# A change to a kernel

A Trainium2 kernel in raw Bass. Each change is traced through the code before it is run; then its result is given, and at the end why.

## The inputs

From the reference program:

~~~python
D_MODEL = 2048
BATCH = 1
SEQ = 256
DEPTH = 1
HEAD_DIM = 64
N_HEADS_SWA = 16
N_KV_SWA = 2
N_HEADS_FOX = 16
WINDOW = 128
BLOCK = 128
D_FF = 5632
CONV_WIDTH = 3
EPS = 1e-6
D_SWA = N_HEADS_SWA * HEAD_DIM
D_KV_SWA = N_KV_SWA * HEAD_DIM
D_FOX = N_HEADS_FOX * HEAD_DIM
D_MIX = D_SWA + D_FOX
D_IN = D_SWA + 2 * D_KV_SWA + 3 * D_FOX + N_HEADS_FOX
HEAD_DIM_2 = 128
DIL_PATTERNS = ((128, 1), (512, 4), (2048, 16))
A_HEADS_PER_GROUP = 4
A_HEADS = A_HEADS_PER_GROUP * len(DIL_PATTERNS)
A_OUT = A_HEADS_PER_GROUP * HEAD_DIM_2
B_HEADS = 8
B_WIDTH = B_HEADS * HEAD_DIM_2
MOBA_BLOCK = 256
MOBA_TOPK = 3
MOBA_CHUNK = 32
N_HEADS_TOTAL = A_HEADS + B_HEADS
N_BUCKETS = 32
MAX_DISTANCE = 2048
D_FF_2 = 4 * D_MODEL
SCALE = HEAD_DIM_2 ** -0.5
A_QKV = 3 * A_HEADS * HEAD_DIM_2
B_QKV = 3 * B_WIDTH
IN_WIDTH = A_QKV + B_QKV + 2 * D_MODEL
_drawn_inputs = setup_inputs
def setup_inputs(seed=0):
    out = dict(first_inputs(seed))
    for name, value in second_inputs(seed + 1).items():
        if name != "x":
            out[name + "_2"] = value
    return out
def setup_inputs(seed=0):
    import zlib
    import numpy as np
    out = dict(_drawn_inputs(seed))
    spreads = {}
    factors = {'conv_b': 3.313,
     'g_mix_2': 8.0,
     'q_norm_a_2': 8.0,
     'k_norm_a_2': 8.0,
     'q_norm_b_2': 8.0,
     'k_norm_b_2': 8.0,
     'g_mlp_2': 4.324}
    for name, (base, spread) in spreads.items():
        noise = np.random.default_rng([zlib.crc32(name.encode()), seed]).standard_normal(out[name].shape)
        drawn = base * np.exp(spread * noise) if base else spread * noise
        out[name] = __import__('jax').numpy.asarray(drawn.astype(out[name].dtype))
    for name, factor in factors.items():
        out[name] = (out[name] * factor).astype(out[name].dtype)
    return out
~~~

## The kernel

This version passes the check below. Parts that the changes do not touch are left out, as marked.

~~~python
from contextlib import ExitStack
import numpy as np
import concourse.bass as bass
from concourse import mybir
F32 = mybir.dt.float32
F32R = mybir.dt.float32r
ALU = mybir.AluOpType
ACT = mybir.ActivationFunctionType
AX = mybir.AxisListType
P = 128
T = 256
D = 2048
KT = D // P
EPS = 1e-6
# ... lines 15 to 17 left out
N_SWA = 16
N_KV = 2
N_FOX = 16
# ... lines 21 to 45 left out
HEADS_IT = 5
# ... lines 47 to 148 left out
        before = self.start[p - 1] // self.blocks + AHEAD if p else AHEAD - 1
        return range(before + 1, until + 1)
def make_stages():
# ... lines 152 to 157 left out
    for c, n in enumerate(CHUNKS1):
# ... lines 159 to 167 left out
class Chain:
    def __init__(self, eng, sem, per, index):
        self.eng, self.sem, self.per, self.base, self.n = eng, sem, per, index * per, 0
    def __call__(self, ins):
        ins.then_inc(self.sem, 1)
        self.n += 1
        self.eng.wait_ge(self.sem, self.base + self.n)
    def end(self):
        assert self.n == self.per, (self.n, self.per)
def build(nc, dram, out):
# ... lines 178 to 185 left out
    with ctx:
        def sb(name, shape, dt=F32):
            return ctx.enter_context(nc.sbuf_tensor(name, shape, dt))
        def sem(name):
            return ctx.enter_context(nc.semaphore(name))
# ... lines 191 to 211 left out
        ms = sb("ms", [P, 8])
        rs = sb("rs", [P, 8])
# ... lines 214 to 217 left out
        eps = sb("eps", [P, 1])
# ... lines 219 to 238 left out
        def in2_acc(g, h):
            return ((SB[2], SB[3]), G)[g % 2][h]
# ... lines 241 to 244 left out
        def token_banks(it):
            return (SB[2], SB[3]) if it % 2 == 0 else (SB[0], SB[4])
# ... lines 247 to 256 left out
        def mix_banks(p):
            return ((G[0], G[1]), (SB[2], SB[3]), (SB[0], SB[4]), (SB[1], MB))[p]
        def mix_steps(k):
            return [due for f in range(MIX_PARTS[2]) if mix_block(f)[0] == k for due in mix_due(f)]
        def gate(p, half):
            return heads[:, (2 * p + half) * 512:(2 * p + half + 1) * 512]
        def in2_scores(g):
            return SB[0] if g % 2 == 0 else SB[4]
        TURN_A = (0, 4, 1)
        def turn_bank(it, s):
            return SB[TURN_A[s]] if s < 3 else in2_scores(5 * it + s)
        upbf = upb[:, :, :].rearrange("p a t -> p (a t)")
        decay = [upbf[:, i * 384:(i + 1) * 384] for i in range(2)]
        def hb(i, n=T):
            return heads[:, i * T:i * T + n]
        q_swa, q_fox, k_fox, k_swa = (hb(i) for i in range(4))
        b_fox = hb(6)
        forget = hb(4, 2 * T)
        bias_swa = [hb(7), hb(8)]
        qk = [hb(2 * s, 2 * T) for s in range(5)]
        ub = [heads[:, i * 258:(i + 1) * 258] for i in range(4)]
        cv = [heads[:, 4 * 258 + i * T:4 * 258 + (i + 1) * T] for i in range(4)]
        yT = y[:, :, :].rearrange("p (h k) t -> p h (k t)", h=2)
        yflat = y[:, :, :].rearrange("p k t -> p (k t)")
        probs = [yflat[:, s * 384:(s + 1) * 384] for s in range(5)]
        probsT = [yflat[:, (5 + s) * 384:(6 + s) * 384] for s in range(5)]
        ident = cs[:, CS["ident"]:CS["ident"] + P]
        ones = cs[:, CS["ones"]:CS["ones"] + P]
        triu = cs[:, CS["triu"]:CS["triu"] + P]
        def cst(name, n=1):
            return cs[:, CS[name]:CS[name] + n]
        def par(name, k=0, n=1):
            o = PV[name]
            if isinstance(k, int):
                return pv[:, o + k:o + k + n]
            return pv[:, bass.ds(k + o, n)]
        G = [ctx.enter_context(nc.psum_tensor(f"G{i}", [P, 512], F32)) for i in range(2)]
        SB = [ctx.enter_context(nc.psum_tensor(f"SB{i}", [P, 512], F32)) for i in range(5)]
        MB = ctx.enter_context(nc.psum_tensor("MB", [P, 512], F32))
        landed = [sem(f"landed{i}") for i in range(RAW_SLOTS)]
        landed8 = [sem(f"landed_in2_{i}") for i in range(8)]
        hi_done, lo_done = sem("hi_done"), sem("lo_done")
        unit_used = sem("unit_used")
        mt_done = sem("mt_done")
        tmp_done = sem("tmp_done")
        summed = sem("summed")
        ev_done = sem("ev_done")
        gains_in, const_in, masks_in = sem("gains_in"), sem("const_in"), sem("masks_in")
        x_in = [sem(f"x_in{j}") for j in range(4)]
        bias_in = [sem(f"bias_in{i}") for i in range(5)]
        prep = sem("prep")
        rows_in_sb, rows_out, rows_ps = sem("rows_in_sb"), sem("rows_out"), sem("rows_ps")
        bias_used = sem("bias_used")
# ... lines 310 to 315 stand in the diff
        t_mm, t_copy, o_mm, o_sq, o_acc, og_done = (
            sem(f"att1_{n}") for n in ("turned", "copied", "outputs", "squares", "added", "gained"))
        pos_done, v_mm, v_copy = sem("pos_done"), sem("v_turned"), sem("v_copied")
        smax_c, pre_c = sem("maxima_step"), sem("sink_added")
        z_c, lf_mm, lf_copy, c_mm, c_done = (sem(f"forget_{n}") for n in ("step", "turned", "copied", "summed", "ready"))
        forget_out, forget_in = sem("forget_rows_out"), sem("forget_rows_in")
        maxima2, exps2, recips2, probs2, turned2, copied2, outputs2, join2 = (
            sem(f"att2_{n}") for n in ("maxima", "exps", "recips", "probs", "turned", "copied", "outputs", "join"))
        scores2 = sem("att2_scores")
        copied2_third = sem("att2_third_copied")
        hn_sq, hn_mm, hn_ms, hn_pow, hn_done, hn_k = (
            sem(f"head_norm_{n}") for n in ("sq", "turned", "ms", "pow", "done", "keys"))
        y_step, sqy, sqa, yg = sem("y_step"), sem("y_squared"), sem("squares_added"), sem("y_gained")
        u_scaled, conv_step, gelu_done, u_used, u_done = (
            sem(f"hidden_{n}") for n in ("scaled", "conv", "gelu", "product", "copied"))
        r_done = sem("relu_squared")
        sig_done, mix_c, mixed_done = sem("sigmoid_done"), sem("gated"), sem("mixed_done")
        mix_half, mix_turned = sem("mix_first_half"), sem("mix_turned")
        x_added, res_dve, x_done = (sem(f"x_{n}") for n in ("added", "residual", "done"))
        stored = sem("stored")
        back_mm, back_added = sem("turned_back"), sem("added_back")
        low_mm, low_step = sem("low_products"), sem("low_scaled")
        NORM_BEFORE = {"up1_0": (3,), "in2": (5,)}
        NORM_IN = {"pre": 0, "up1_0": 4, "in2": 6, "up2_0": 7}
        GAIN = {0: "pre_mix", 1: "pre_ffn", 2: "g_mix2", 4: "g_mlp2"}
        FILL = {"pre": 0, "up1_0": 1, "in2": 2, "out2": 3, "up2_0": 4}
        ACC_DONE = {0: (nfold, 5), 4: (nfold, 10), 6: (nfold, 15), 1: (o_acc, 15), 2: (o_acc, 16),
                    3: (sqa, KT - 1), 5: (sqa, 2 * (KT - 1)), 7: (sqa, 3 * (KT - 1))}
        FILL_IN = {3: (3, 1, 4), 5: (3, 1, 4)}
        ATTENTION_TILES = 16 + A_SLOTS + B_HEADS
        GROUP = {"A": (0, (0, 1, 2)), "3": (1, (3,)), "4": (2, (4,))}
        ST_NOW = [None, None, None, None]
        def tile_of(tensor, i):
            if isinstance(i, int):
                return tensor[:, i, :]
            return tensor[:, bass.ds(i, 1), :].rearrange("p a t -> p (a t)")
        def splits_when(st, it, p, last):
            if isinstance(it, int) and (st.name, it) in (("out2", 0), ("up1_0", 1)):
                return "after"
            if isinstance(it, int) and (st.name, it, p) == ("in1", 0, 2):
                return "after"
            if isinstance(it, int) and it == 0 and st.name == "out1":
                return "after"
            return "after" if is_wide(st, it) and p == WIDE[st.name] - 1 or st.name == "pre" and p else "before"
        APART = ("out1", f"dn1_{len(CHUNKS1) - 1}", "out2", f"dn2_{F2T // KT - 1}")
        def apart(st, p, last):
            return last and p == st.nm - 1 and st.name in APART
        def input_of(st, p):
            on_a = st.name == "out1" or st.name[:3] in ("dn1", "up2")
            return aS if on_a else hS
        def is_wide(st, it):
            return st.wide and isinstance(it, int) and it == 0
        def accumulator(st, it, p):
            if st.name == "pre" and p == 2:
                return SB[2]
            if is_wide(st, it) and st.name == "up1_0":
                return (G[st.bank(0)], G[st.bank(1)], SB[2], SB[3])[p]
            if is_wide(st, it):
                return (G[st.bank(0)], SB[2], SB[3], G[st.bank(1)])[p]
# ... lines 375 to 385 left out
        def scaled(eng, chain, a, b):
            tiles = slice(a, b)
            r = SB[1][:, 0:T].unsqueeze(1).to_broadcast([P, b - a, T])
            chain(eng.tensor_tensor(y[:, tiles, :], y[:, tiles, :], r, ALU.mult))
# ... lines 390 to 392 left out
        COPIED = {n: i + 1 for i, n in enumerate((0, 1, 2, 4, 6, 7))}
# ... lines 394 to 396 left out
        def product(eng, st, name, it):
# ... lines 398 to 405 left out
            eng.tensor_tensor(o, cv[p - 1], cv[p], ALU.mult).then_inc(u_used, 1)
# ... lines 407 to 454 left out
        for _c, _n in enumerate(CHUNKS1):
# ... lines 456 to 496 left out
        def _(sp):
# ... lines 498 to 546 left out
            for st in stages:
# ... lines 548 to 552 left out
                def one(it):
                    for k in range(1 if st.name == "pre" else 0, st.units):
                        if st.name == "in2":
                            turn, at = divmod(k, 3 * HEADS_IT)
                            if at == (5 if turn else 0):
                                if turn:
                                    sp.wait_ge(bias_used, 5 * (turn - 1) + 3)
                                load_bands(turn, range(3))
                            if at == 11:
                                if turn:
                                    sp.wait_ge(bias_used, 5 * turn)
                                load_bands(turn, range(3, 5))
# ... lines 565 to 585 left out
        for c, n in enumerate(CHUNKS1):
# ... lines 587 to 593 left out
        NORMS = [("x", D), (0, N_SWA * HD1), (1, N_FOX * HD1), (0, D), ("x", D), (0, D), ("x", D), (0, D)]
# ... lines 595 to 597 left out
        def _(pe):
            def mm(o, w, m, start, stop):
                return pe.matmul(o, w, m, start=start, stop=stop, skip_group_check=False)
            def idle_work(n):
                for _ in range(n):
                    mm(SB[3][:, 0:T], ident, cs[:, 0:T], True, True)
# ... lines 604 to 716 left out
            def turn_mixed(it, halves):
                for m in range(4):
                    for half in halves:
                        o = m % 2 * T + half * P
                        end = pe.transpose((SB[0], SB[4])[m // 2][:, o:o + P], gate(0, half)[:, m * P:(m + 1) * P], ident)
# ... lines 722 to 902 left out
            def norm_sums(n):
                src, _ = NORMS[n]
# ... lines 905 to 910 left out
                for c in range(2):
                    total = y[:, 0, c * P:(c + 1) * P] if src == "x" else acc[:, src, c * P:(c + 1) * P]
                    end = mm(SB[4 * c][:, 0:1], total, ones[:, 0:1], True, not split_sum)
                    if c == 0 and n in (3, 5):
                        end.then_inc(unit_used, 1)
                if split_sum:
# ... lines 917 to 919 left out
                    for c in range(2):
                        end = mm(SB[4 * c][:, 0:1], sq2[:, c * P:(c + 1) * P], ones[:, 0:1], False, True)
                end.then_inc(nsum, 1)
                if n in FILL_IN:
                    idle_work(FILL_IN[n][1])
            def norm_spread(n):
                pe.wait_ge(npow, n + 1)
# ... lines 927 to 930 left out
                for c in range(2):
                    end = mm(SB[1][:, c * P:(c + 1) * P], rs[:, c:c + 1].to_broadcast([P, P]), ident, True, True)
# ... lines 933 to 935 left out
            def scores(b, it):
# ... lines 937 to 941 left out
                for par_ in range(2):
                    at = slice(64 * par_, 64 * par_ + 64)
                    bank = SB[2 * b + par_]
# ... lines 945 to 947 left out
            def turn(bank, pr):
# ... lines 949 to 951 left out
            def step(name, it):
# ... lines 953 to 961 left out
                elif name == "P2":
                    pe.wait_ge(z_c, 6)
                    pe.wait_ge(rows_in_sb, 1)
                    for c in range(2):
                        end = pe.transpose(SB[4][:, c * P:(c + 1) * P], sq[:, T + c * P:T + (c + 1) * P], ident)
                    end.then_inc(lf_mm, 1)
                elif name == "P3":
                    pe.wait_ge(lf_copy, 1)
                    mm(SB[4][:, 0:P], og[:, 0, 0:P], triu, True, True)
                    mm(SB[4][:, P:T], og[:, 0, 0:P], ones, True, False)
                    mm(SB[4][:, P:T], og[:, 0, P:T], triu, False, True).then_inc(c_mm, 1)
                elif name in ("S0", "S1") and ST_NOW[0] == "in1":
                    scores(int(name[1]), it)
                elif name == "V":
# ... lines 976 to 978 left out
                    for c in range(2):
                        end = pe.transpose(SB[4][:, c * P:(c + 1) * P], vT[:, c * P:(c + 1) * P], ident)
                    end.then_inc(v_mm, 1)
                elif name in ("T0", "T1"):
                    b = int(name[1])
                    pe.wait_ge(s_norm, 2 * it + b + 1)
                    for s in (2 * b, 2 * b + 1):
                        end = turn(SB[s], probs[s])
# ... lines 987 to 1000 left out
                elif name[0] == "B":
# ... lines 1002 to 1014 left out
                    for c in range(4):
                        bank, at = (SB[1], in2_scores(h))[c // 2], c % 2 * P
# ... lines 1017 to 1026 left out
                elif name[0] == "T":
                    b, ss = GROUP[name[1]]
                    pe.wait_ge(probs2, 3 * it + b + 1)
                    for s in ss:
                        end = turn(turn_bank(it, s), probs[s])
# ... lines 1032 to 1044 left out
            for _ in range(9):
                mm(SB[3][:, 0:T], pv[:, 0:P], pv[:, 0:T], True, True)
            for st in stages:
# ... lines 1048 to 1050 left out
                if st.name == "in1":
                    pe.wait_ge(masks_in, 32)
                    mm(SB[4][0:A_HEADS + B_HEADS, 0:N_DIST], tab[0:N_BUCKETS + 4, 0:A_HEADS + B_HEADS],
# ... lines 1054 to 1062 left out
        def _(act):
# ... lines 1064 to 1112 left out
            def mtile(st, it, p, last):
# ... lines 1114 to 1125 left out
                if last and p == 0 and st.next and st.next.name in NORM_BEFORE:
                    act.activation(warm[:, :], eps[:, 0:1], ACT.Sqrt)
# ... lines 1128 to 1137 left out
                scale = HD1 ** -0.5 if st.name == "in1" and p < 2 else 1.0
                act.activation(tmp[:, st.bank(p), :], accumulator(st, it, p)[:, T:], ACT.Copy, scale=scale).then_inc(tmp_done, 1)
# ... lines 1140 to 1142 left out
                if st.name == "pre" and p == 2:
# ... lines 1144 to 1146 left out
                    act.activation(sq2[:, :], sq2[:, :], ACT.Ln, bias=1.0).then_inc(z_c, 1)
            def exps(slots, nms_):
                for s, m in zip(slots, nms_):
                    for n, cols in ((0, slice(0, P)), (1, slice(P, P + T))):
                        end = act.activation(probs[s][:, cols], probs[s][:, cols], ACT.Exp, bias=nm[:, m, n:n + 1],
                                             accum_out=den[:, s, n:n + 1])
                return end
            def scales(slots, nms_):
                for s, m in zip(slots, nms_):
                    for n, cols in ((0, slice(0, P)), (1, slice(P, P + T))):
                        end = act.activation(probs[s][:, cols], probs[s][:, cols], ACT.Copy, scale=rden[:, m, n:n + 1])
                return end
            def step(name, it):
                if name[:6] == "spread":
                    spread(int(name[6]))
                elif name[0] == "Y":
# ... lines 1163 to 1175 left out
                    if stage != "out2":
                        act.activation(tile_of(y, m), tile_of(y, m), ACT.Copy,
                                       scale=par("post_mix" if stage == "out1" else "post_ffn", m)).then_inc(yg, 1)
                elif name[0] == "H":
# ... lines 1180 to 1184 left out
                    act.activation(tile_of(aS, m)[:, 0:T], tile_of(x, m), ACT.Copy, scale=par("g_mlp2", m)).then_inc(h_hi, 1)
# ... lines 1186 to 1196 left out
                elif name == "V":
                    act.wait_ge(v_mm, it + 2)
                    act.activation(vN[:, 1, :, :].rearrange("p a b -> p (a b)"), SB[4][:, 0:T], ACT.Copy).then_inc(v_copy, 1)
                elif ST_NOW[1] == "in1" and name[0] == "S":
# ... lines 1201 to 1203 left out
                    if b == 0:
                        for j in range(2):
                            act.activation(esk[:, j, :], nm[:, j, :], ACT.Exp, bias=par("sinks", 8 * j + it))
# ... lines 1207 to 1218 left out
                    act.activation(sq2[:, :], MB[:, 0:T], ACT.Square).then_inc(o_sq, 1)
                elif name[0] == "G":
                    p = int(name[1])
                    c = int(ST_NOW[1][4])
                    i = 2 * sum(CHUNKS1[:c]) + it * 4 + p
                    act.wait_ge(conv_step, 3 * i + 3)
                    act.activation(cv[p], cv[p], ACT.Gelu_apprx_tanh).then_inc(gelu_done, 1)
                elif name == "Q":
                    act.wait_ge(mt_done, ST["in2"].g(0, it) + 1)
                    if it == 0:
                        act.wait_ge(npow, 7)
                    else:
                        act.wait_ge(hn_ms, it)
                    unread = [sq2[:, :], vT[:, :], acc[:, 1, :]]
                    for c, h, part in in2_parts(it):
                        if part == 2:
                            continue
                        square = unread.pop()
                        for half in range(2):
                            junk = square[:, half * P:(half + 1) * P]
                            at = in2_column(h, part, half)
                            end = act.activation(junk, in2_acc(it, half)[:, c * P:(c + 1) * P], ACT.Square,
                                                 scale=rs[:, half:half + 1], accum_out=ssq[:, at:at + 1])
                    end.then_inc(hn_sq, 1)
                    for c, h, part in in2_parts(it):
                        if part < 2:
                            continue
                        for half in range(2):
                            end = act.activation(vN[:, h % HEADS_IT, half, :], in2_acc(it, half)[:, c * P:(c + 1) * P], ACT.Copy,
                                                 scale=rs[:, half:half + 1])
                    end.then_inc(tmp_done, 1)
                elif name[0] == "B":
                    s = int(name[1])
                    act.wait_ge(hn_mm, 5 * it + s + 1)
                    act.activation(qk[s][:, T:], in2_scores(5 * it + s)[:, 0:T], ACT.Copy, scale=par("ka" if s < 3 else "kb")).then_inc(hn_k, 1)
                elif name in ("S2", "S3", "S4"):
                    b, ss = GROUP["A" if name == "S2" else name[1]]
                    act.wait_ge(maxima2, 3 * it + b + 1)
                    exps(ss, [ss[0]] * len(ss)).then_inc(exps2, 1)
                elif name[0] == "D":
                    b, ss = GROUP[name[1]]
                    act.wait_ge(recips2, 3 * it + b + 1)
                    scales(ss, [ss[0]] * len(ss)).then_inc(probs2, 1)
                elif name == "TA":
                    act.wait_ge(turned2, 3 * it + 1)
                    act.activation(probsT[2], turn_bank(it, 2)[:, 0:384], ACT.Copy).then_inc(copied2_third, 1)
                elif name[0] == "O":
                    b, ss = GROUP[name[1]]
                    act.wait_ge(outputs2, 3 * it + b + 1)
                    act.activation(tile_of(aS, it if b == 0 else A_SLOTS + 2 * it + b - 1)[:, 0:T], MB[:, 0:T],
                                   ACT.Copy).then_inc(a_hi, 1)
# ... lines 1270 to 1278 stand in the diff
                act.activation(rsb[:, src if n in (1, 2) else 0, :], SB[1][:, 0:T], ACT.Copy).then_inc(ncopy, 1)
            def fill_x(f, n):
                def leading(j):
                    for t in range(4 * j, 4 * j + 4):
                        wait_x(act, n, t)
                        act.activation(hS[:, t, 0:T], x[:, t, :], ACT.Copy, scale=par(GAIN[f], t)).then_inc(h_hi, 1)
                def squares(j):
                    act.activation(y[:, 4 * j:4 * j + 4, :], x[:, 4 * j:4 * j + 4, :], ACT.Square).then_inc(nsq, 1)
                if f == 0:
                    act.wait_ge(gains_in, 16)
                    for j in range(4):
                        if j >= 2:
                            split(stages[0], 0, 0, (j - 2,))
                        leading(j)
                    split(stages[0], 0, 1)
                    squares(0)
                    squares(1)
                    split(stages[0], 0, 2)
                    squares(2)
                    squares(3)
                else:
                    for j in range(4):
                        leading(j)
                        squares(j)
            def mix_stage(st):
                for it in range(st.iters):
                    last = it == st.iters - 1
                    for k in range(st.units):
                        if it == 0:
                            ST_NOW[1] = "in2"
                            for name, of in mix_steps(k):
                                step(name, of)
                            ST_NOW[1] = st.name
                        look_ahead(st, it, k)
                        if it and k == 1:
                            act.wait_ge(mix_turned, it)
                            for pair in range(2):
                                t = 4 * (it - 1) + 2 * pair
                                act.activation(y[:, t:t + 2, :], (SB[0], SB[4])[pair][:, :].rearrange("p (m t) -> p m t", m=2),
                                               ACT.Copy).then_inc(mixed_done, 2)
                        if k in (4, 8):
                            p = k // 4 - 1
                            act.wait_ge(mt_done, st.g(it, p) + 1)
                            for half in range(2):
                                end = act.activation(gate(p, half), mix_banks(p)[half][:, :], ACT.Sigmoid,
                                                     scale=rs[:, half:half + 1])
                            end.then_inc(sig_done, 1)
                        if last and k == 8:
                            act.wait_ge(mixed_done, MIX_KEPT)
                            for t in range(0, MIX_KEPT, 4):
                                act.activation(hS[:, t:t + 4, 0:T], y[:, t:t + 4, :], ACT.Copy).then_inc(h_hi, 4)
                act.wait_ge(mix_turned, st.iters)
                for pair in range(2):
                    t = MIX_KEPT + 2 * pair
                    act.activation(hS[:, t:t + 2, 0:T], (SB[0], SB[4])[pair][:, :].rearrange("p (m t) -> p m t", m=2),
                                   ACT.Copy).then_inc(h_hi, 2)
            act.wait_ge(half_set, 2)
            act.activation(warm[:, :], nhalf[:, 0:1], ACT.Copy)
            for st in stages:
# ... lines 1338 to 1344 left out
                if st.name == "in1":
                    act.wait_ge(rows_ps, 1)
                    act.activation(bias5[0:A_HEADS + B_HEADS, :, :].rearrange("h a b -> h (a b)")[:, 0:N_DIST],
                                   SB[4][0:A_HEADS + B_HEADS, 0:N_DIST], ACT.Copy).then_inc(rows_in_sb, 1)
# ... lines 1349 to 1356 left out
        def _(dve):
# ... lines 1358 to 1439 left out
            def read_apart(st, it, p):
# ... lines 1441 to 1443 left out
                if st.name == "out1":
                    m = it * 4 + p // 2
                    dve.tensor_tensor(low, low, rsb[:, 1, :], ALU.mult).then_inc(low_step, 1)
# ... lines 1447 to 1449 left out
                    dve.tensor_tensor(og[:, 1, :], high, rsb[:, 1, :], ALU.mult).then_inc(ev_done, 1)
# ... lines 1451 to 1475 left out
            def read_out(st, it, p):
# ... lines 1477 to 1482 left out
                def times_rms(dest):
# ... lines 1484 to 1486 left out
                    dve.tensor_tensor(dest, dest, rsb[:, 0, :], ALU.mult).then_inc(ev_done, 1)
# ... lines 1488 to 1493 left out
                if name == "pre":
                    if p < 2:
                        scaled_to((k_swa, vT[:, :])[p])
                    else:
# ... lines 1498 to 1503 left out
                        dve.scalar_tensor_tensor(sq2[:, :], z, -1.0, z, ALU.mult, ALU.min).then_inc(z_c, 1)
# ... lines 1505 to 1507 left out
                        dve.tensor_scalar(lf, lf, cst("sgn"), None, ALU.mult).then_inc(z_c, 1)
                elif name == "in1":
                    if p < 2:
                        dve.scalar_tensor_tensor((q_swa, q_fox)[p], A, HD1 ** -0.5, B, ALU.mult, ALU.add).then_inc(summed, 1)
# ... lines 1512 to 1514 left out
                elif name == "out1":
# ... lines 1516 to 1519 left out
                    c = Chain(dve, y_step, 3, m)
# ... lines 1521 to 1523 left out
                    c(dve.tensor_tensor(half, half, rsb[:, p % 2, :], ALU.mult))
# ... lines 1525 to 1548 left out
                elif name[:3] == "up2":
                    scaled_to(ub[p][:, 0:T])
                    self_wait()
                    dve.scalar_tensor_tensor(cv[p], ub[p][:, 0:T], 0.0, ub[p][:, 0:T], ALU.max, ALU.mult).then_inc(r_done, 1)
# ... lines 1553 to 1559 left out
            def step(name, it):
# ... lines 1561 to 1571 left out
                elif name == "L2":
                    dve.wait_ge(lf_mm, 1)
                    dve.tensor_copy(og[:, 0, :], SB[4][:, 0:T]).then_inc(lf_copy, 1)
                elif name == "L3":
                    dve.wait_ge(c_mm, 1)
                    dve.tensor_scalar(b_fox, SB[4][:, 0:T], cst("mB"), cst("cB"), ALU.mult, ALU.add).then_inc(c_done, 1)
                elif st == "in1" and name == "R0":
                    for half in range(2):
                        o = CS["slope"] + 8 * half
                        col = cs[:, o + it:o + it + 1] if isinstance(it, int) else cs[:, bass.ds(it + o, 1)]
                        end = dve.scalar_tensor_tensor(bias_swa[half], cst("dist", T), col, cst("window", T),
                                                       ALU.mult, ALU.add)
# ... lines 1584 to 1591 left out
                elif st == "in1" and name[0] == "S":
# ... lines 1593 to 1597 left out
                    c = Chain(dve, smax_c, 1, q)
                    for par_ in range(2):
                        m = bias_swa[par_] if b == 0 else decay[par_]
                        parts = (m[:, P:T], m[:, 0:T]) if b == 0 else (m[:, 0:P], m[:, P:P + T])
                        end = logits(2 * b + par_, parts, SB[2 * b + par_])
                    c(end)
                    c.end()
                    for s in (2 * b, 2 * b + 1):
                        if b == 0:
                            k = 8 * s + it
                            ns = nsink[:, k:k + 1] if isinstance(k, int) else nsink[:, bass.ds(k, 1)]
                            end = dve.tensor_scalar(nm[:, s, :], mx[:, s, :], -1.0, ns, ALU.mult, ALU.min)
                        else:
                            end = dve.tensor_scalar(nm[:, s, :], mx[:, s, :], -1.0, None, ALU.mult)
                    end.then_inc(s_nm, 1)
                elif st == "in1" and name[0] == "E":
# ... lines 1614 to 1622 left out
                    dve.reciprocal(rden[:, ss, :], src[:, ss, :]).then_inc(s_rden, 1)
                elif name in ("T0", "T1"):
                    b = int(name[1])
                    dve.wait_ge(t_mm, 2 * it + b + 1)
                    dve.tensor_copy(probsT[2 * b], SB[2 * b][:, 0:384])
                    dve.tensor_copy(probsT[2 * b + 1], SB[2 * b + 1][:, 0:384]).then_inc(t_copy, 1)
                elif name in ("O0", "O1"):
# ... lines 1630 to 1632 left out
                    dve.tensor_scalar(og[:, b, :], MB[:, 0:T], par("grp", 8 * b + it), None, ALU.mult).then_inc(og_done, 1)
# ... lines 1634 to 1641 left out
                elif name[0] == "F" and st[:3] == "up1":
# ... lines 1643 to 1646 left out
                    c = Chain(dve, conv_step, 3, i)
# ... lines 1648 to 1653 left out
                    c(dve.tensor_scalar(cv[p], ub[p][:, 0:T], w(0), w(3), ALU.mult, ALU.add))
                    c(dve.scalar_tensor_tensor(cv[p], ub[p][:, 1:1 + T], w(1), cv[p], ALU.mult, ALU.add))
                    c(dve.scalar_tensor_tensor(cv[p], ub[p][:, 2:2 + T], w(2), cv[p], ALU.mult, ALU.add))
# ... lines 1657 to 1663 left out
                elif name == "Q":
                    columns = in2_columns(it)
                    dve.wait_ge(hn_sq, it + 1)
                    dve.tensor_scalar(ms5[:, columns], ssq[:, columns], 1.0 / HD2, EPS, ALU.mult, ALU.add).then_inc(hn_ms, 1)
                elif name == "R":
                    dve.wait_ge(hn_pow, it + 1)
                    dve.wait_ge(tmp_done, ST["in2"].t(0, it) + 1)
                    for c, h, part in in2_parts(it):
# ... lines 1672 to 1675 left out
                        for half in range(2):
                            to = (2 * part + half) * P
                            at = in2_column(h, part, half)
                            end = dve.tensor_scalar(in2_normed(h)[:, to:to + P], in2_acc(it, half)[:, c * P:(c + 1) * P],
                                                    rs[:, half:half + 1], rs5[:, at:at + 1], ALU.mult, ALU.mult)
                    end.then_inc(ev_done, 1)
                elif name[0] == "B":
                    s = int(name[1])
                    dve.wait_ge(hn_mm, 5 * it + s + 1)
                    dve.tensor_scalar(qk[s][:, 0:T], SB[1][:, 0:T], gqs[:, 0:1] if s < 3 else gqs[:, 1:2], None,
                                      ALU.mult).then_inc(hn_done, 1)
                elif name[0] == "S":
                    s = int(name[1])
                    h = 5 * it + s
                    dve.wait_ge(scores2, h + 1)
                    dve.wait_ge(bias_in[s], 16 * it + 16)
                    carry_waits(s)
                    logits(s, (bias5[:, s, ::-1][:, P:T], bias5[:, s, ::-1][:, 0:T]), in2_scores(h)).then_inc(bias_used, 1)
                    if s >= 2:
                        b, ss = GROUP["A" if s == 2 else str(s)]
                        q = 3 * it + b
                        dve.wait_ge(bias_used, h + 1)
                        src = mx[:, s, :]
                        if s == 2:
                            dve.tensor_reduce(mjoin[:, :], mx[:, 0:3, :].rearrange("p s n -> p n s"), AX.X, ALU.max).then_inc(join2, 1)
                            dve.wait_ge(join2, 2 * it + 1)
                            src = mjoin[:, :]
                        dve.tensor_scalar(nm[:, ss[0], :], src, -1.0, None, ALU.mult).then_inc(maxima2, 1)
                elif st == "in2" and name[0] == "D":
                    b, ss = GROUP[name[1]]
                    q = 3 * it + b
                    dve.wait_ge(exps2, q + 1)
                    src = den[:, ss[0], :]
                    if b == 0:
                        dve.tensor_reduce(dsum[:, 0, :], den[:, 0:3, :].rearrange("p s n -> p n s"), AX.X, ALU.add).then_inc(join2, 1)
                        dve.wait_ge(join2, 2 * it + 2)
                        src = dsum[:, 0, :]
                    dve.reciprocal(rden[:, ss[0], :], src).then_inc(recips2, 1)
                elif name[0] == "T":
                    b, ss = GROUP[name[1]]
                    dve.wait_ge(turned2, 3 * it + b + 1)
                    for s in ss[:2]:
                        end = dve.tensor_copy(probsT[s], turn_bank(it, s)[:, 0:384])
                    end.then_inc(copied2, 1)
                elif name[0] == "O":
                    b, ss = GROUP[name[1]]
                    q = 3 * it + b
                    dst = tile_of(aS, it if b == 0 else A_SLOTS + 2 * it + b - 1)
                    dve.wait_ge(a_hi, KT + q + 1)
                    dve.tensor_tensor(dst[:, T:], MB[:, 0:T], dst[:, 0:T].bitcast(F32), ALU.subtract).then_inc(a_ready, 1)
            def norm(n):
                _, width = NORMS[n]
                dve.wait_ge(nsum, n + 1)
# ... lines 1729 to 1734 stand in the diff
                                         ALU.mult, ALU.subtract).then_inc(h_ready, 1)
            def fill_x(f, n):
                if n:
                    dve.wait_ge(nbc, n)
                    dve.wait_ge(yg, KT * (n // 2 - 1))
                    c = Chain(dve, res_dve, RES_STEPS, n // 2 - 2)
                    done = 0
                    for a, b in RESIDUAL:
                        scaled(dve, c, a, b)
                        for t in range(done, a):
                            low_part(hS[:, t, :], t, f)
                        done = a
                        residual(dve, c, a, b)
                        if n == 4 and a == 4:
                            split(ST["up1_0"], 0, AHEAD, (1,))
                        if n == 6 and a in (6, 8):
                            split(ST["in2"], 0, AHEAD, (a // 2 - 1,))
                    for t in range(done, KT):
                        low_part(hS[:, t, :], t, f)
                    c.end()
                    return
                for j in range(4):
                    if j >= 2:
                        split(stages[0], 0, 0, (j - 2,))
                    for t in range(4 * j, 4 * j + 4):
                        low_part(hS[:, t, :], t, f)
            def mix_stage(st):
                def gated(p, half):
                    return dve.tensor_tensor(gate(p, half), gate(p, half), mix_banks(2 + p)[half][:, :], ALU.mult)
                def joined(a, b):
                    return dve.tensor_tensor(heads[:, a * 512:b * 512], heads[:, a * 512:b * 512],
                                             heads[:, (2 + a) * 512:(2 + b) * 512], ALU.add)
                for it in range(st.iters):
                    last = it == st.iters - 1
                    for k in range(st.units):
                        if it == 0:
                            ST_NOW[2] = "in2"
                            for name, of in mix_steps(k):
                                step(name, of)
                            ST_NOW[2] = st.name
                        if last and k == 10:
                            dve.wait_ge(mix_half, 1)
                            dve.wait_ge(sig_done, 2 * it + 2)
                            gated(1, 0).then_inc(mix_c, 1)
                            dve.wait_ge(mix_c, it + 1)
                            dve.wait_ge(ev_done, st.g(it, 2) + 1)
                            joined(0, 1).then_inc(mix_c, 1)
                        if not (last and k == 11):
                            look_ahead(st, it, k)
                        if last and k == 8:
                            dve.wait_ge(mt_done, st.g(it, 1) + 1)
                            for t in range(0, MIX_KEPT, 4):
                                dve.wait_ge(h_hi, KT * FILL["out2"] + t + 4)
                                dve.tensor_tensor(hS[:, t:t + 4, T:], y[:, t:t + 4, :], hS[:, t:t + 4, 0:T].bitcast(F32),
                                                  ALU.subtract).then_inc(h_ready, 4)
                        if k == 9:
                            dve.wait_ge(mt_done, st.g(it, 2) + 1)
                            dve.wait_ge(sig_done, 2 * it + 1)
                            gated(0, 0)
                            gated(0, 1).then_inc(ev_done, 3)
                        if k == 11:
                            dve.wait_ge(mt_done, st.g(it, 3) + 1)
                            dve.wait_ge(sig_done, 2 * it + 2)
                            if not last:
                                gated(1, 0)
                            gated(1, 1).then_inc(ev_done, 1)
                            dve.wait_ge(ev_done, st.g(it, 3) + 1)
                            joined(1 if last else 0, 2).then_inc(mix_c, 1)
                for pair in range(2):
                    t = MIX_KEPT + 2 * pair
                    dve.wait_ge(h_hi, KT * FILL["out2"] + t + 2)
                    dve.tensor_tensor(hS[:, t:t + 2, T:], (SB[0], SB[4])[pair][:, :].rearrange("p (m t) -> p m t", m=2),
                                      hS[:, t:t + 2, 0:T].bitcast(F32), ALU.subtract).then_inc(h_ready, 2)
                look_ahead(st, st.iters - 1, st.units - 1)
            dve.wait_ge(gains_in, 16)
            dve.tensor_scalar(nsink[:, :], par("sinks", 0, N_SWA), -1.0, None, ALU.mult)
            dve.tensor_scalar(gqs[:, 0:1], par("qa"), HD2 ** -0.5, None, ALU.mult)
            dve.tensor_scalar(gqs[:, 1:2], par("qb"), HD2 ** -0.5, None, ALU.mult)
            dve.memset(acc[:, :, :], 0.0).then_inc(prep, 1)
            dve.wait_ge(prep, 1)
            n_memset = 1
# ... lines 1816 to 1823 stand in the diff
                    n = NORM_IN[st.name]
                    fill_x(FILL[st.name], n)
                    if st.name == "pre":
                        split(st, 0, 1)
                        fold(dve, n, 0, 1)
                        split(st, 0, 2)
                        fold(dve, n, 1, 5)
                    if st.name == "in2":
                        look_ahead(st, 0, 1)
                        look_ahead(st, 0, 2)
                    if st.name == "up1_0":
                        fold(dve, n, 0, 3)
                        split(st, 0, AHEAD + 1)
                    elif st.name == "in2":
                        fold(dve, n, 0, 5)
                if st.name == "out1":
                    n_memset += 1
                if st.name in (last1, "out2"):
                    dve.wait_ge(nsum, {last1: 4, "out2": 6}[st.name])
                    n_memset += 1
                    dve.memset(acc[:, 0, :], 0.0).then_inc(prep, 1)
                    dve.wait_ge(prep, n_memset)
                if st.name == "up1_0":
                    for i in range(4):
                        end = dve.memset(ub[i][:, 0:2], 0.0)
                    n_memset += 1
                    end.then_inc(prep, 1)
                    dve.wait_ge(prep, n_memset)
                ST_NOW[2] = st.name
                if st.name == "in2":
                    in2_stage(st)
                elif st.name == "mix2":
                    mix_stage(st)
                else:
                    run_stage(dve, st, step, mtile)
# ... lines 1859 to 1865 stand in the diff
            def power(n):
                pool.wait_ge(nms, n + 1)
                pool.tensor_tensor(rs[:, 0:2], ms[:, 0:2], nhalf[:, 0:2], ALU.pow).then_inc(npow, 1)
            def step(name, it):
                st = ST_NOW[3]
                if name[0] == "Y":
                    before = {"out1": 0, last1: 1, "out2": 2}[st]
                    if isinstance(it, int) and it == 3 and name == "Y3":
                        return
                    i = it * 4 + (int(name[1]) + KT * before)
                    pool.wait_ge(sqy, i + 1)
                    if w0(i - before):
                        pool.wait_ge(sqa, i - before)
                    pool.tensor_tensor(acc[:, 0, :], acc[:, 0, :], sq2[:, :], ALU.add).then_inc(sqa, 1)
                elif name[0] == "X":
                    p = int(name[1])
                    first = 2 * sum(CHUNKS1[:int(st[4])])
                    i = first + it * 4 + p
                    if isinstance(i, int) and i == 0:
                        pool.wait_ge(ncopy, COPIED[NORM_IN["up1_0"]])
                    pool.wait_ge(ev_done, ST[st].g(it, p) + 1)
                    if w0(i - 3):
                        pool.wait_ge(conv_step, 3 * (i - 3))
                    pool.tensor_tensor(ub[p][:, 2:2 + T], upb[:, p, :], rsb[:, 0, :],
                                       ALU.mult).then_inc(u_scaled, 1)
                elif name[0] == "M":
                    if not last_product(st, name, it):
                        product(pool, st, name, it)
            def forget_bands(iters):
                pool.wait_ge(c_done, 1)
                pool.dma_start(forget_rows, b_fox[0:N_FOX, :]).then_inc(forget_out, 16)
                pool.wait_ge(forget_out, 16)
                for it in range(iters):
                    if it:
                        pool.wait_ge(pos_done, 2 * it)
                    rows = bass.AP(forget_rows.tensor, 2 * it * T, [[0, P], [1, 2 * T]])
                    pool.dma_start(forget, rows).then_inc(forget_in, 16)
            for st in stages:
                if st.name == "in1":
                    forget_bands(st.iters)
                for n in (1, 2) if st.name == "out1" else ():
                    power(n)
                if st.name in NORM_IN:
                    n = NORM_IN[st.name]
                    power(n)
                ST_NOW[3] = st.name
                if st.name == "in2":
                    for g in range(GROUPS_IN2):
                        columns = in2_columns(g)
                        pool.wait_ge(hn_ms, g + 1)
                        pool.tensor_tensor(rs5[:, columns], ms5[:, columns], nhalf[:, 0:columns.stop - columns.start],
# ... lines 1917 to 1949 left out
def distance_rows():
# ... lines 1951 to 1954 left out
    for g, (window, r) in enumerate(GROUPS):
# ... lines 1956 to 1970 left out
def lay_out(a):
# ... lines 1972 to 1988 left out
    for c, n in enumerate(CHUNKS1):
# ... lines 1990 to 2035 left out
~~~

## The check

Each version is built for the chip and then run in the instruction-level simulator with its race detector on. The run must end, and the outputs must be finite and agree with the reference within bounds. A version can fail by a data race, a semaphore race, a deadlock, NaN or inf, wrong values, a read of memory that it has not written, or a refusal by the build. The simulator fills memory that was never written with NaN and refuses most reads of bytes that still belong to an earlier tile.

## Change 1, to the kernel above

~~~diff
--- before.py
+++ after.py
@@ -310,6 +310,7 @@
         h_ready, h_hi = sem("h_ready"), sem("h_hi")
         a_ready, a_hi = sem("a_ready"), sem("a_hi")
         half_set = sem("half_set")
+        root_step, root_taken, quarter_done = sem("root_step"), sem("root_taken"), sem("quarter_done")
         nsq, nfold, nsum, nms, npow, nbc, ncopy = (
             sem(f"norm_{n}") for n in ("sq", "fold", "sum", "ms", "pow", "spread", "copied"))
         s_mm, s_nm, s_exp, s_rden, s_norm = (sem(f"att1_{n}") for n in ("scores", "maxima", "exps", "recips", "probs"))
@@ -1270,9 +1271,10 @@
             def root(n):
                 act.wait_ge(nsum, n + 1)
                 for c in range(2):
-                    end = act.activation(ms[:, c:c + 1], SB[4 * c][:, 0:1], ACT.Sqrt, bias=eps[:, 0:1],
-                                         scale=1.0 / NORMS[n][1])
-                end.then_inc(nms, 1)
+                    if c:
+                        act.wait_ge(quarter_done, 2 * ((n - 3) // 2) + 1)
+                    act.activation(ms[:, c:c + 1], SB[4 * c][:, 0:1], ACT.Sqrt, bias=eps[:, 0:1],
+                                   scale=0.25 / NORMS[n][1]).then_inc(*((nms, 1) if c else (root_taken, 1)))
             def spread(n):
                 src, _ = NORMS[n]
                 act.wait_ge(nbc, n + 1)
@@ -1729,6 +1731,22 @@
                 for c in range(2):
                     end = dve.tensor_scalar(ms[:, c:c + 1], SB[4 * c][:, 0:1], 1.0 / width, EPS, ALU.mult, ALU.add)
                 end.then_inc(nms, 1)
+            def heron(n):
+                dve.wait_ge(nsum, n + 1)
+                turn = (n - 3) // 2
+                for i, c in enumerate((1, 0)):
+                    if i:
+                        dve.wait_ge(root_taken, turn + 1)
+                    dve.tensor_scalar(ms[:, 2 + c:3 + c], SB[4 * c][:, 0:1], 0.25 / NORMS[n][1], 0.25 * EPS,
+                                      ALU.mult, ALU.add).then_inc(quarter_done, 1)
+                dve.wait_ge(quarter_done, 2 * turn + 2)
+                dve.wait_ge(nms, n + 1)
+                c = Chain(dve, root_step, 3, turn)
+                c(dve.reciprocal(ms[:, 4:6], ms[:, 0:2]))
+                c(dve.tensor_tensor(ms[:, 4:6], ms[:, 4:6], ms[:, 2:4], ALU.mult))
+                c(dve.tensor_tensor(ms[:, 4:6], ms[:, 4:6], ms[:, 0:2], ALU.add))
+                c.end()
+                dve.reciprocal(rs[:, 0:2], ms[:, 4:6]).then_inc(npow, 1)
             def low_part(dst, t, f):
                 dve.wait_ge(h_hi, t + (KT * f + 1))
                 dve.scalar_tensor_tensor(dst[:, T:], tile_of(x, t), par(GAIN[f], t), dst[:, 0:T].bitcast(F32),
@@ -1816,8 +1834,7 @@
             for st in stages:
                 for n in NORM_BEFORE.get(st.name, ()):
                     split(st, 0, AHEAD, (0, 1) if st.name == "in2" else (0,))
-                    dve.wait_ge(nms, n + 1)
-                    dve.reciprocal(rs[:, 0:2], ms[:, 0:2]).then_inc(npow, 1)
+                    heron(n)
                 if st.name == "in1":
                     dve.wait_ge(masks_in, 32)
                 if st.name in ("pre", "up1_0", "in2"):
@@ -1859,7 +1876,7 @@
         @block.gpsimd
         def _(pool):
             pool.memset(nhalf[:, :], -0.5).then_inc(half_set, 1)
-            pool.memset(eps[:, :], EPS).then_inc(half_set, 1)
+            pool.memset(eps[:, :], 0.25 * EPS).then_inc(half_set, 1)
             pool.wait_ge(half_set, 2)
             def mtile(st, it, p, last):
                 pass
~~~

### Trace

1. The diff, hunk by hunk.
   - Three semaphores are added: `root_step`, `root_taken` and `quarter_done`.
   - `root(n)` on ScalarE keeps two Sqrt reads, of `SB[0][:, 0:1]` and `SB[4][:, 0:1]` into `ms[:, 0:2]`. The scale becomes a quarter, a wait on `quarter_done` stands before the second, and the increments are `root_taken` then `nms`.
   - `heron(n)` is new on VectorE. It reads the same two banks into `ms[:, 2:4]`, works in `ms[:, 4:6]` and writes `rs[:, 0:2]`.
   - The stage loop calls `heron(n)` in place of the `nms` wait and reciprocal.
   - `eps` is memset to `0.25 * EPS`.

2. Trips. `NORM_BEFORE = {"up1_0": (3,), "in2": (5,)}` gives `heron` n = 3 and n = 5, so `turn = (n - 3) // 2` is 0 and 1. The norms of `NORM_IN` get `ms` from `norm(n)` and `power(n)`. ScalarE's calls of `root` are in left-out lines. The old VectorE wait `nms >= n + 1` at n = 3 and 5 identifies the matching pair, because `root` was the producer there.

3. Semaphore values for turn 0. ScalarE passes `nsum >= 4`, reads SB[0], and raises `root_taken` to 1. VectorE passes `nsum >= 4`, takes c = 1 first, reads SB[4], and raises `quarter_done` to 1. ScalarE then meets `quarter_done >= 1` and reads SB[4]. VectorE meets `root_taken >= 1`, reads SB[0], and raises `quarter_done` to 2. ScalarE raises `nms` to 4, and VectorE waits 2 and 4. In turn 1 the waits are `nsum >= 6`, `quarter_done >= 3`, `root_taken >= 2`, `quarter_done >= 4` and `nms >= 6`. Each crossed wait depends on the other engine's first read, so the pair forms no cycle.

4. Do the two engines collide in a PSUM bank? The Trainium skill's PSUM page says that two engines reading one bank and quadrant at once already raise the collision. The first reads are on SB[0] (ScalarE) and SB[4] (VectorE). ScalarE's SB[4] read follows the completion of VectorE's SB[4] read through `quarter_done`, and VectorE's SB[0] read follows ScalarE's through `root_taken`. No bank is shared in time.

5. Can TensorE overwrite SB[0] or SB[4] while the new reads run? After `norm_sums(3)` it does idle work in SB[3], and `norm_spread` waits `npow >= n + 1` and writes SB[1]. The `npow` increment comes from the last reciprocal, issued after VectorE has waited both `quarter_done` increments and `nms`. All four reads are complete by then. The next sums in those banks, for n = 4, need the folded squares of an `x` whose residual waits `nbc`, behind that spread. Nothing printed writes those banks in between.

6. Could `quarter_done` be met by a different increment? Only VectorE raises it. The value 2·turn + 1 is reached by the first increment of the turn, and the previous turn ended with a wait on its full count. `root_taken` has one producer and one increment per turn. `root_step` has base 0, then 3, and `Chain` waits each step; `end()` sees three. The counts agree.

7. Data hazards in `ms`. `ms[:, 2:4]` is written by two instructions, and `quarter_done >= 2 * turn + 2` covers both before the multiply. `ms[:, 0:2]` needs both roots: column 0 is covered by `root_taken` and column 1 by `nms`. The three steps on `ms[:, 4:6]` are each read only after the preceding `Chain` wait. The Trainium skill's Vector page warns that a same-engine read after write needs that wait, and the final reciprocal also follows one. Readers of `rs` wait `npow`, as they did for the old reciprocal.

8. Reuse in turn 1. ScalarE writes `ms[:, 0:1]` after `nsum >= 6`. Heron 3's last read of it was its third chained step, waited before `npow`. Norm 4's values were read by `power(4)` before its `npow`, and `nsum` for n = 5 lies far downstream. VectorE's rewrites of columns 2 to 5 follow its own waited reads. The reciprocal's read of `ms[:, 4:6]` at turn 0 is behind `npow`, which everything up to turn 1 passes through. `ms` has 8 columns, so index 5 is inside.

9. Arithmetic. Let v = sum/width + EPS. ScalarE gives s = sqrt(0.25·sum/width + 0.25·EPS), about sqrt(v)/2. VectorE gives q = v/4 by `0.25 / NORMS[n][1], 0.25 * EPS`. Then q/s + s is about sqrt(v)/2 + sqrt(v)/2 = sqrt(v), one Newton step for the root. The reciprocal is the old value of `rs`, slightly more exact. Widths for n = 3 and 5 are both D. The other printed use of `eps` is `warm`, a Sqrt whose result is scratch, still of a positive number. `norm(n)` uses the constant EPS itself, so quartering the tile leaves it alone.

10. Does the new mutual dependence close a cycle with other work? VectorE runs `split(st, 0, AHEAD, ...)` before `heron`, and ScalarE's second root now needs VectorE to have passed that split. If ScalarE did its share of the same split only after `root`, the two would block. ScalarE's order at this point and the body of `split` are left out. The printed VectorE line placed that split ahead of the old critical reciprocal, which fits ScalarE parts that come before the root, but it does not prove it. This stays as residual risk and not as a finding.

11. Legality and build. VectorE `tensor_scalar` from PSUM has one PSUM input and writes fp32 SBUF. The `tensor_tensor` and `reciprocal` operands are `[P, 2]` fp32 in SBUF. `.then_inc(*(...))` unpacks a semaphore and 1. The name `c` is rebound to a `Chain` only after the loop that uses it as an index. Three more semaphores are small against the 256 on the core, of which some are reserved. `half_set` still counts two memsets, and both engines' constants are behind it or are immediates.

12. Weighing. The riskiest new access is the pair of reads of SB[0] and SB[4] by two engines, closed by `root_taken` and `quarter_done` taken in opposite bank order. Values, counts and `ms` hazards all close. Only the hidden place of ScalarE's split before `root` could turn this into a deadlock. The forecast is that the version passes.

Verdict before the run: it passes the check (chance of passing: 86 in 100).

### Result

The version passed the check. It also gave the right result on a Trainium2 chip.

## Why change 1 passed

A near version failed with a data race:

~~~text
PsumBankConflict: PSUM bank conflict (core 0): Activation READ(SB0) and the earlier DVE READ(SB0) both use PSUM bank 2, partitions 0-31, and nothing orders them: the earlier instruction is DVE instruction #627 and engine Activation is only synchronized with DVE instructions through #625.
Prior Instruction I-19145 : DVE TensorScalarPtr wait:S[norm_sum]>=4 out=[dt.float32@ms_set+2:[[8, 128], [1, 1]]] in=[dt.float32@SB0_set:[[512, 128], [1, 1]], 0.0001220703125, 0.00000025] op0=AluOpType.mult reverse0=False op1=AluOpType.add reverse1=False apply_transpose=False is_tensor_scalar_addr=False is_scalar_tensor_tensor=False is_tensor_tensor_scan=False negate_second_output=False 
[cut]
~~~

From that version to this one (the hunks that bear on the fault; one other is left out):

~~~diff
--- before.py
+++ after.py
@@ -1272,7 +1272,8 @@
                 act.wait_ge(nsum, n + 1)
                 for c in range(2):
-                    end = act.activation(ms[:, c:c + 1], SB[4 * c][:, 0:1], ACT.Sqrt, bias=eps[:, 0:1],
-                                         scale=0.25 / NORMS[n][1])
-                end.then_inc(nms, 1)
+                    if c:
+                        act.wait_ge(quarter_done, 2 * ((n - 3) // 2) + 1)
+                    act.activation(ms[:, c:c + 1], SB[4 * c][:, 0:1], ACT.Sqrt, bias=eps[:, 0:1],
+                                   scale=0.25 / NORMS[n][1]).then_inc(*((nms, 1) if c else (root_taken, 1)))
             def spread(n):
                 src, _ = NORMS[n]
@@ -1733,13 +1734,18 @@
             def heron(n):
                 dve.wait_ge(nsum, n + 1)
-                for c in range(2):
-                    dve.tensor_scalar(ms[:, 2 + c:3 + c], SB[4 * c][:, 0:1], 0.25 / NORMS[n][1], 0.25 * EPS, ALU.mult, ALU.add)
+                turn = (n - 3) // 2
+                for i, c in enumerate((1, 0)):
+                    if i:
+                        dve.wait_ge(root_taken, turn + 1)
+                    dve.tensor_scalar(ms[:, 2 + c:3 + c], SB[4 * c][:, 0:1], 0.25 / NORMS[n][1], 0.25 * EPS,
+                                      ALU.mult, ALU.add).then_inc(quarter_done, 1)
+                dve.wait_ge(quarter_done, 2 * turn + 2)
                 dve.wait_ge(nms, n + 1)
-                c = Chain(dve, root_step, 4, (n - 3) // 2)
+                c = Chain(dve, root_step, 3, turn)
                 c(dve.reciprocal(ms[:, 4:6], ms[:, 0:2]))
                 c(dve.tensor_tensor(ms[:, 4:6], ms[:, 4:6], ms[:, 2:4], ALU.mult))
                 c(dve.tensor_tensor(ms[:, 4:6], ms[:, 4:6], ms[:, 0:2], ALU.add))
-                c(dve.reciprocal(rs[:, 0:2], ms[:, 4:6]))
                 c.end()
+                dve.reciprocal(rs[:, 0:2], ms[:, 4:6]).then_inc(npow, 1)
             def low_part(dst, t, f):
                 dve.wait_ge(h_hi, t + (KT * f + 1))
~~~

The easiest place to break is the pair of banks that both engines now read after the same `nsum` increment: SB[0] and SB[4]. ScalarE reads SB[0] first and raises `root_taken`. VectorE, through `for i, c in enumerate((1, 0))`, reads SB[4] first and raises `quarter_done`. ScalarE's second read waits `quarter_done` at 1, then 3; VectorE's second waits `root_taken` at 1, then 2. Each wait needs only the other engine's first read, so no bank is shared in time and the pair forms no cycle.

The near version read SB[0] first on both engines behind `norm_sum` >= 4. Its message names VectorE instruction #627, `TensorScalarPtr` on SB0, and Activation's read of SB0, synchronized only through #625. The differing lines that remove this are VectorE's reversed bank order, the increments of `root_taken` and `quarter_done`, and the two crossed waits. The deciding rule is on the Trainium skill's PSUM page and in the message: two engines in one bank and quadrant with nothing ordering them are a conflict, even read against read.

The differing lines also give `npow` its increment, on the last reciprocal. No printed line of the near version raises it at n = 3, so the wait in `norm_spread` would likely have hung; not run, since the conflict came first.

The values hold too: q = v/4 and s near sqrt(v)/2 give q/s + s near sqrt(v). The message's 0.0001220703125 is 0.25/2048, and its 0.00000025 is 0.25 * EPS.

The trace in hindsight. The forecast was right. One clause of step 2 is loose: `power(n)` reads `ms` and writes `rs`, so only `norm(n)` fills `ms`; nothing in the argument rests on it. Steps 3 and 4 decided it: the recounted waits are `nsum` 4 and 6, `quarter_done` 1, 2, 3, 4, `root_taken` 1, 2 and `nms` 4, 6, and the opposite bank order separates the reads. Step 5 rightly placed the last reciprocal's `npow` behind all four reads.

Step 2 inferred the calls of `root` from the old VectorE wait, and step 10 left open the order of ScalarE's share of `split`, both on left-out lines. The pass settles that no cycle arises there in the simulator, and the correct chip run showed no hang.

To carry over. When a second engine starts to read PSUM results that another engine already reads, check read against read in each bank and quadrant, and that completion increments separate the pairs without a circular wait. Check too that every rewritten producer still raises the semaphore its consumers wait on.
